# A change to a kernel

A Trainium2 kernel in Tile. Each change is traced through the code before it is run; then its result is given, and at the end why.

## The inputs

From the reference program:

~~~python
D_MODEL = 1024
BATCH = 1
SEQ = 1024
DEPTH = 1
MEM_LEN = 256
RET_HEADS = 8
RET_DK = 64
RET_DV = 64
RET_CHUNK = 128
RET_WIDTH = RET_HEADS * RET_DV
RET_THETA_BASE = 10000.0
DIFF_HEADS = 4
DIFF_DQK = 64
DIFF_DV = 2 * DIFF_DQK
DIFF_WIDTH = DIFF_HEADS * DIFF_DV
Q_BLOCK = 128
MIX_WIDTH = RET_WIDTH + DIFF_WIDTH
RET_QK_COLS = RET_HEADS * RET_DK
DIFF_QK_COLS = DIFF_HEADS * 2 * DIFF_DQK
IN_SIZES = (RET_QK_COLS, RET_QK_COLS, RET_WIDTH, RET_WIDTH, DIFF_QK_COLS, DIFF_QK_COLS, DIFF_WIDTH)
IN_COLS = 2 * RET_QK_COLS + 2 * RET_WIDTH + 2 * DIFF_QK_COLS + DIFF_WIDTH
XATTN_HEADS = 4
XATTN_DH = D_MODEL // XATTN_HEADS
FFN_HIDDEN = -(-(8 * D_MODEL) // (3 * 256)) * 256
EPS = 1e-6
kernel_name = "hymba_retention_diffattn_memxattn_swiglu"
_drawn_inputs = setup_inputs
def setup_inputs(seed: int = 0) -> dict:
    key = jax.random.key(seed)
    ks = jax.random.split(key, 24)
    f32 = jnp.float32
    def w(k, shape, fan_in):
        return jax.random.normal(k, shape, f32) * (fan_in ** -0.5)
    def gain(k, shape):
        return 1.0 + 0.02 * jax.random.normal(k, shape, f32)
    L = DEPTH
    return {
        "x": jax.random.normal(ks[0], (BATCH, SEQ, D_MODEL), f32),
        "mem": jax.random.normal(ks[1], (BATCH, MEM_LEN, D_MODEL), f32),
        "norm_mix": gain(ks[2], (L, D_MODEL)),
        "w_in": w(ks[3], (L, D_MODEL, IN_COLS), D_MODEL),
        "diff_q_gain": gain(ks[4], (L, DIFF_DQK)),
        "diff_k_gain": gain(ks[5], (L, DIFF_DQK)),
        "diff_lambda": 0.1 * jax.random.normal(ks[6], (L, 4, DIFF_DQK), f32),
        "diff_subln": gain(ks[7], (L, DIFF_DV)),
        "group_scale": gain(ks[8], (L, MIX_WIDTH)),
        "w_out": w(ks[9], (L, MIX_WIDTH, D_MODEL), MIX_WIDTH),
        "norm_x": gain(ks[10], (L, D_MODEL)),
        "norm_mem": gain(ks[11], (L, D_MODEL)),
        "xq": w(ks[12], (L, D_MODEL, D_MODEL), D_MODEL),
        "xkv": w(ks[13], (L, D_MODEL, 2 * D_MODEL), D_MODEL),
        "xq_gain": gain(ks[14], (L, XATTN_DH)),
        "xk_gain": gain(ks[15], (L, XATTN_DH)),
        "xo": w(ks[16], (L, D_MODEL, D_MODEL), D_MODEL),
        "norm_ffn": gain(ks[17], (L, D_MODEL)),
        "w_gate": w(ks[18], (L, D_MODEL, FFN_HIDDEN), D_MODEL),
        "w_up": w(ks[19], (L, D_MODEL, FFN_HIDDEN), D_MODEL),
        "w_down": w(ks[20], (L, FFN_HIDDEN, D_MODEL), FFN_HIDDEN),
    }
def setup_inputs(seed=0):
    import zlib
    import numpy as np
    out = dict(_drawn_inputs(seed))
    spreads = {}
    factors = {'diff_q_gain': 6.183,
     'diff_k_gain': 5.316,
     'diff_subln': 5.216,
     'group_scale': 4.805,
     'norm_x': 8.0,
     'norm_mem': 8.0,
     'xq_gain': 8.0,
     'xk_gain': 8.0,
     'norm_ffn': 13.698}
    for name, (base, spread) in spreads.items():
        noise = np.random.default_rng([zlib.crc32(name.encode()), seed]).standard_normal(out[name].shape)
        drawn = base * np.exp(spread * noise) if base else spread * noise
        out[name] = __import__('jax').numpy.asarray(drawn.astype(out[name].dtype))
    for name, factor in factors.items():
        out[name] = (out[name] * factor).astype(out[name].dtype)
    return out
~~~

## The kernel

This version passes the check below.

~~~python
from contextlib import ExitStack
import numpy as np
import concourse.bacc as bacc
import concourse.bass as bass
import concourse.tile as tile
from concourse import bass_utils, mybir
F32 = mybir.dt.float32
F32R = mybir.dt.float32r
I32 = mybir.dt.int32
AF = mybir.ActivationFunctionType
ALU = mybir.AluOpType
AX = mybir.AxisListType
P = 128
S = 1024
D = 1024
NT = 8
KB = 8
M = 256
HID = 2816
NH = HID // P
EPS = 1e-6
MAGIC = 0x5F3759DF
FFN_CHUNKS = [4, 4, 4, 4, 4, 2]
G_MIX, G_MEM, G_GS, G_SUB, G_DQ, G_DK, G_XQ, G_XK = 0, 8, 16, 24, 25, 26, 27, 29
NG = 31
U_RET, U_DIF, U_OUT, U_KV, U_XQ, U_XO, U_GU, U_DN = 0, 16, 28, 36, 52, 60, 68, 112
NU = 134
NW, NST, NT4, NH1, NH5, LEAD = 11, 3, 6, 12, 8, 4
TC = {}
PIN = True
AT_R = (0, 2, 3, 5)
AT_D = (0, 2, 3)
def body(ctx, tc, a, out):
    nc = tc.nc
    ve, sc, gp, sp = nc.vector, nc.scalar, nc.gpsimd, nc.sync
    class pe:
        @staticmethod
        def matmul(*args, **kw):
            return tc.keep_in_program_order(nc.tensor.matmul(*args, **kw))
        @staticmethod
        def transpose(*args, **kw):
            return tc.keep_in_program_order(nc.tensor.transpose(*args, **kw))
    cp = ctx.enter_context(tc.tile_pool(name="const", bufs=1))
    big = ctx.enter_context(tc.tile_pool(name="big", bufs=2))
    stp = ctx.enter_context(tc.tile_pool(name="stp", bufs=NST))
    up = ctx.enter_context(tc.tile_pool(name="up", bufs=NW))
    kvp = ctx.enter_context(tc.tile_pool(name="kvp", bufs=2))
    tp4 = ctx.enter_context(tc.tile_pool(name="tp4", bufs=NT4))
    sm = ctx.enter_context(tc.tile_pool(name="sm", bufs=2))
    drp = ctx.enter_context(tc.tile_pool(name="drp", bufs=1, space=bass.MemoryType.DRAM))
    ps_mm = ctx.enter_context(tc.tile_pool(name="ps_mm", bufs=2, space=bass.MemoryType.PSUM))
    ps_s = ctx.enter_context(tc.tile_pool(name="ps_s", bufs=2, space=bass.MemoryType.PSUM))
    ps_ms = ctx.enter_context(tc.tile_pool(name="ps_ms", bufs=2, space=bass.MemoryType.PSUM))
    def t4(name, dt=F32):
        return tp4.tile([P, 1024], dt, tag="t4", name=name)
    def kv8(name, dt=F32):
        return kvp.tile([P, 2, 1024], dt, tag="kv", name=name)
    def mm(name):
        return ps_mm.tile([P, 512], F32, tag="mm", name=name)
    def ms(name):
        return ps_ms.tile([P, 512], F32, tag="ms", name=name)
    def s2(name):
        return ps_s.tile([P, 1024], F32, tag="S", name=name)
    def small(n, tag, name):
        return sm.tile([P, n], F32, tag=tag, name=name)
    def bc(ap, n):
        return ap.unsqueeze(2).broadcast_to([ap.shape[0], ap.shape[1], n])
    def low(eng, dst, src, hi):
        eng.tensor_tensor(out=dst, in0=src, in1=hi.bitcast(F32), op=ALU.subtract)
    def raw(name):
        return stp.tile([P, 1024], F32, tag="st", name=name)
    def unit(i, name, eng=None, pool=None, heng=None, stage=raw, pin=False):
        st = stage(f"st_{name}")
        sp.dma_start(st, a["w"][i])
        hi, lo = ((pool or up).tile([P, 1024], F32R, tag="w", name=f"u{x}_{name}") for x in "hl")
        if heng is None:
            c = sc.copy(hi, st)
            if pin:
                tc.keep_in_program_order(c)
        else:
            heng.tensor_copy(hi, st)
        low(eng or gp, lo, st, hi)
        return hi, lo
    def mm3(ps, pairs, start=True, stop=True):
        n = len(pairs)
        for i, ((lh, ll), (rh, rl)) in enumerate(pairs):
            pe.matmul(ps, lh, rh, start=start and i == 0, stop=False)
            pe.matmul(ps, lh, rl, start=False, stop=False)
            pe.matmul(ps, ll, rh, start=False, stop=stop and i == n - 1)
    def mmf(ps, pairs):
        n = len(pairs)
        for i, (l, r) in enumerate(pairs):
            pe.matmul(ps, l, r, start=i == 0, stop=i == n - 1)
    def rsqrt(ss, n, mean, name):
        xh = small(32, "rs_x", f"rx_{name}")[:, :n]
        y = small(32, "rs_y", f"ry_{name}")[:, :n]
        w = small(32, "rs_w", f"rw_{name}")[:, :n]
        ve.tensor_scalar(out=xh, in0=ss, scalar1=-0.5 * mean, scalar2=-0.5 * EPS, op0=ALU.mult, op1=ALU.add)
        ve.tensor_scalar(out=ss, in0=ss, scalar1=mean, scalar2=EPS, op0=ALU.mult, op1=ALU.add)
        ve.tensor_scalar(out=y.bitcast(I32), in0=ss.bitcast(I32), scalar1=1, scalar2=None,
                         op0=ALU.logical_shift_right)
        ve.tensor_scalar(out=y.bitcast(I32), in0=y.bitcast(I32), scalar1=-1, scalar2=MAGIC,
                         op0=ALU.mult, op1=ALU.add)
        for it in range(3):
            if n == 1:
                ve.scalar_tensor_tensor(out=w, in0=y, scalar=xh, in1=y, op0=ALU.mult, op1=ALU.mult)
            else:
                ve.tensor_tensor(out=w, in0=y, in1=y, op=ALU.mult)
                ve.tensor_tensor(out=w, in0=w, in1=xh, op=ALU.mult)
            dst = ss if it == 2 else y
            ve.scalar_tensor_tensor(out=dst, in0=w, scalar=1.5, in1=y, op0=ALU.add, op1=ALU.mult)
    def halves(name):
        return [big.tile([P, KB, 2, 512], F32R, tag="A", name=f"{name}{h}") for h in range(2)]
    def tok(hv, k, t):
        ap = hv[t // 4]
        o = (t % 4) * P
        return ap[:, k, 0, o:o + P], ap[:, k, 1, o:o + P]
    p1 = ExitStack()
    c1 = p1.enter_context(tc.tile_pool(name="c1", bufs=1))
    h1p = p1.enter_context(tc.tile_pool(name="h1p", bufs=NH1))
    h5p = p1.enter_context(tc.tile_pool(name="h5p", bufs=NH5))
    uqp = p1.enter_context(tc.tile_pool(name="uqp", bufs=2))
    t4p = p1.enter_context(tc.tile_pool(name="t4p", bufs=3))
    def h1(name, dt=F32):
        return h1p.tile([P, 256], dt, tag="h1", name=name)
    def t4b(name):
        return t4p.tile([P, 1024], F32, tag="t4b", name=name)
    def h5(name):
        return h5p.tile([P, P], F32, tag="h5", name=name)
    def const(pool, name, shape, eng=gp):
        t = pool.tile(list(shape), F32, tag=name, name=name)
        eng.dma_start(t, a[name])
        return t
    gains = const(cp, "gains", (P, NG), eng=sc)
    lam_t = c1.tile([P, 384], F32, tag="lam", name="lam_t")
    lamv = lam_t[:, 0:256].rearrange("p (a d) -> p a d", a=4)
    sc.dma_start(lamv, a["lamv"])
    xT = halves("xT")
    order = [("d", 0), ("r", 0), ("d", 1), ("r", 1), ("d", 2), ("r", 2), ("d", 3), ("r", 3)]
    def load_part(kind, g, i):
        if kind == "r":
            return unit(U_RET + 4 * g + i, f"r{g}_{i}", eng=gp, pin=PIN)
        return unit(U_DIF + 3 * g + i, f"d{g}_{i}", pool=uqp if i == 0 else up, pin=PIN)
    xst, xnt = {}, {}
    def load_xT(q, j, stage):
        st = stage(f"xs{q}_{j}")
        xst[q, j] = st.rearrange("p (k t) -> p k t", k=4)
        sp.dma_start(xst[q, j], a["xT"][:, 4 * j:4 * j + 4, 256 * q:256 * q + 256])
        if q:
            g = bc(gains[:, G_MIX + 4 * j:G_MIX + 4 * j + 4], 256)
            tc.keep_in_program_order(gp.tensor_tensor(out=xst[q, j], in0=xst[q, j], in1=g, op=ALU.mult))
    def load_x(t, stage):
        xnt[t] = stage(f"x_{t}")
        sp.dma_start(xnt[t], a["x"][t])
    def split_x(q, j):
        s3 = xst.pop((q, j))
        hv, o = xT[q // 2], 256 * (q % 2)
        if q:
            hi, lo = (hv[:, 4 * j:4 * j + 4, x, o:o + 256] for x in range(2))
            sc.copy(hi, s3)
            low(ve, lo, s3, hi)
            return
        for i in range(4):
            k = 4 * j + i
            g = gains[:, G_MIX + k:G_MIX + k + 1]
            sc.activation(hv[:, k, 0, o:o + 256], s3[:, i], AF.Copy, scale=g)
            ve.scalar_tensor_tensor(out=hv[:, k, 1, o:o + 256], in0=s3[:, i], scalar=g,
                                    in1=hv[:, k, 0, o:o + 256].bitcast(F32), op0=ALU.mult, op1=ALU.subtract)
    rstd = cp.tile([P, NT], F32, tag="rstd", name="rstd")
    rstd2 = cp.tile([P, NT], F32, tag="rstd2", name="rstd2")
    def token_norm(q):
        for t in (2 * q, 2 * q + 1):
            xt = xnt.pop(t)
            sc.activation(xt, xt, AF.Square, accum_out=rstd[:, t:t + 1])
        sl = rstd[:, 2 * q:2 * q + 2]
        with tc.high_priority():
            rsqrt(sl, 2, 1.0 / D, f"x{q}")
        ve.tensor_tensor(out=rstd2[:, 2 * q:2 * q + 2], in0=sl, in1=sl, op=ALU.mult)
    w0 = [unit(U_DIF, "d0_0", eng=ve, pool=uqp)]
    for j in range(2):
        load_xT(0, j, raw)
        split_x(0, j)
    w0 += [unit(U_DIF + i, f"d0_{i}", eng=ve, heng=ve, stage=t4) for i in (1, 2)]
    ones = const(cp, "ones", (P, 3))
    ident = const(cp, "ident", (P, P))
    tab = const(c1, "tab", (P, NT, 2, 32))
    causal = const(c1, "causal", (P, P))
    zeta = const(c1, "zeta", (P, 8))
    load_xT(1, 0, t4)
    load_xT(1, 1, t4)
    for t in range(2):
        load_x(t, t4)
    load_xT(2, 0, raw)
    load_xT(2, 1, raw)
    load_x(2, raw)
    load_x(3, t4)
    load_xT(3, 0, t4)
    load_xT(3, 1, t4)
    for t in range(4, 8):
        load_x(t, t4 if t < 7 else raw)
    gx = cp.tile([P, 11], F32, tag="gx", name="gx")
    ve.tensor_scalar(out=gx[:, 0:4], in0=gains[:, G_GS:G_GS + 4], scalar1=0.5, scalar2=None, op0=ALU.mult)
    ve.tensor_scalar(out=gx[:, 4:8], in0=gains[:, G_GS + 4:G_GS + 8], scalar1=gains[:, G_SUB:G_SUB + 1],
                     scalar2=0.8, op0=ALU.mult, op1=ALU.mult)
    ve.tensor_scalar(out=gx[:, 8:9], in0=gains[:, G_DK:G_DK + 1], scalar1=0.125, scalar2=None, op0=ALU.mult)
    ve.tensor_scalar(out=gx[:, 9:11], in0=gains[:, G_XK:G_XK + 2], scalar1=1.0 / 16, scalar2=None, op0=ALU.mult)
    ve.tensor_tensor(out=gx[:, 9:11], in0=gx[:, 9:11], in1=gains[:, G_XQ:G_XQ + 2], op=ALU.mult)
    Rs = []
    for i in range(2):
        r = c1.tile([P, P], F32, tag=f"R{i}", name=f"R{i}")
        gp.memset(r, 0.0)
        Rs.append(r)
    mix_d = drp.tile([KB, P, S], F32, tag="mix", name="mix_d")
    mixT = [None, None]
    def to_mix(om, kb, gain):
        mx = []
        def half(h, last):
            pt = ms(f"mt_{kb}_{h}")
            for t in range(4):
                pe.transpose(pt[:, t * P:t * P + P], om[:, (4 * h + t) * P:(4 * h + t + 1) * P], ident)
            if last:
                sc.activation(mixT[h][:, kb, 0, :], pt, AF.Copy, scale=gain)
                ve.scalar_tensor_tensor(out=mixT[h][:, kb, 1, :], in0=pt, scalar=gain,
                                        in1=mixT[h][:, kb, 0, :].bitcast(F32), op0=ALU.mult, op1=ALU.subtract)
                return
            if h == 0:
                mx.append(t4(f"mx{kb}"))
            sc.activation(mx[0][:, 512 * h:512 * h + 512], pt, AF.Copy, scale=gain)
            if h == 1:
                sp.dma_start(mix_d[kb], mx[0])
        return [lambda last: half(0, last), lambda last: half(1, last)]
    log_g = np.log1p(-(2.0 ** (-5.0 - np.arange(8))))
    pend2, pend3 = [], []
    def cols(u, k, n, o=0, w=None):
        kk = 1024 // n
        b = n * (k % kk) + o
        w = n if w is None else w
        hi, lo = u[k // kk]
        return hi[:, b:b + w], lo[:, b:b + w]
    class Ret:
        def __init__(self, g, w):
            self.g, self.w = g, w
            self.msk = c1.tile([P, 2, P], F32, tag="msk", bufs=2, name=f"msk{g}")
            gp.dma_start(self.msk, a["msk"][:, g])
            self.xi = c1.tile([P, P], F32, tag="xi", bufs=2, name=f"xi{g}")
            gp.dma_start(self.xi, a["xi"][:, g])
            self.o, self.rg = t4b(f"ro{g}"), t4b(f"rg{g}")
            self.st = {}
        def gemm(self, t, i):
            if i == 0:
                self.ps = mm(f"g_r{self.g}_{t}")
            g, ps = self.g, self.ps
            mm3(ps, [(tok(xT, k, t), cols(self.w, k, 512)) for k in (2 * i, 2 * i + 1)], start=i == 0, stop=i == 3)
            if i < 3:
                return
            A, B, qk, v = (h1(f"r{x}{g}_{t}") for x in "ABqv")
            v = v[:, 0:P]
            self.st[t] = qk, v
            r32 = lambda ap: ap.rearrange("p (a b) -> p a b", b=32)
            src = r32(ps[:, 0:256])
            cosb = tab[:, t, 0:1, :].broadcast_to([P, 8, 32])
            sinb = tab[:, t, 1:2, :].broadcast_to([P, 8, 32])
            A, B, dst = r32(A), r32(B), r32(qk)
            ve.tensor_tensor(out=A, in0=src, in1=cosb, op=ALU.mult)
            ve.tensor_tensor(out=B, in0=src, in1=sinb, op=ALU.mult)
            gp.tensor_tensor(out=dst[:, 0::2, :], in0=A[:, 0::2, :], in1=B[:, 1::2, :], op=ALU.subtract)
            gp.tensor_tensor(out=dst[:, 1::2, :], in0=A[:, 1::2, :], in1=B[:, 0::2, :], op=ALU.add)
            sc.activation(v, ps[:, 256:384], AF.Copy, scale=rstd[:, t:t + 1])
            sc.activation(self.rg[:, t * P:t * P + P], ps[:, 384:512], AF.Copy, scale=rstd[:, t:t + 1])
        def e1(self, n):
            pass
        e3 = e1
        def m1(self, n):
            qk, v = self.st[n]
            nm = f"{self.g}_{n}"
            tp = ms(f"rt{nm}")
            pe.transpose(tp[:, 0:128], qk[:, 0:128], ident)
            pe.transpose(tp[:, 128:256], qk[:, 128:256], ident)
            self.qT, self.kT = h5(f"rqT{nm}"), h5(f"rkT{nm}")
            ve.tensor_tensor(out=self.qT, in0=tp[:, 0:128], in1=self.xi, op=ALU.mult)
            sc.copy(self.kT, tp[:, 128:256])
            if n < NT - 1:
                self.kz = h5(f"rkz{nm}")
                gp.tensor_tensor(out=self.kz.rearrange("p (h d) -> p h d", h=2),
                                 in0=qk[:, 128:256].rearrange("p (h d) -> p h d", h=2),
                                 in1=bc(zeta[:, 2 * self.g:2 * self.g + 2], 64), op=ALU.mult)
            pend2.append(lambda: self.m2(n))
            pend3.append(lambda: self.m3(n))
        def m2(self, n):
            nm = f"{self.g}_{n}"
            qk, v = self.st[n]
            self.sk = sk = s2(f"rsk{nm}")
            for h in range(2):
                q = slice(64 * h, 64 * h + 64)
                pe.matmul(sk[:, 512 * h:512 * h + P], self.kT[q, :], self.qT[q, :], start=True, stop=True)
            if n < NT - 1:
                pe.matmul(sk[:, 128:256], self.kz, v, start=True, stop=True)
            self.scm = h1(f"rsc{nm}").rearrange("p (h c) -> p h c", h=2)
            ve.tensor_tensor(out=self.scm, in0=sk.rearrange("p (h c) -> p h c", h=2)[:, :, 0:P], in1=self.msk,
                             op=ALU.mult)
        def m3(self, n):
            g = self.g
            qk, v = self.st.pop(n)
            sk = self.sk
            ops = ms(f"rop{g}_{n}")
            if n > 0:
                pe.matmul(ops[:, 0:128], self.qT, Rs[(n - 1) % 2], start=True, stop=False)
            for h in range(2):
                pe.matmul(ops[:, 64 * h:64 * h + 64], self.scm[:, h, :], v[:, 64 * h:64 * h + 64],
                          start=n == 0, stop=n == 0 or h == 1)
            if n < NT - 1:
                for h in range(2):
                    q = slice(64 * h, 64 * h + 64)
                    dst = Rs[n % 2][q, q]
                    kv = sk[q, 128 + 64 * h:192 + 64 * h]
                    if n == 0:
                        ve.tensor_copy(dst, kv)
                    else:
                        ve.scalar_tensor_tensor(out=dst, in0=Rs[(n - 1) % 2][q, q],
                                                scalar=float(np.exp(log_g[2 * g + h] * P)),
                                                in1=kv, op0=ALU.mult, op1=ALU.add)
            sc.copy(self.o[:, n * P:n * P + P], ops[:, 0:128])
            if n == NT - 1:
                self.finish()
        def finish(self):
            g, o, rg = self.g, self.o, self.rg
            ss = small(16, "ss16", f"rss{g}")
            p64 = lambda ap: ap.rearrange("p (a d) -> p a d", d=64)
            sqs = []
            def f0(last):
                sqs.append(t4(f"rsq{g}"))
                sc.activation(sqs[0], o, AF.Square)
                ve.tensor_reduce(out=ss, in_=p64(sqs[0]), axis=AX.X, op=ALU.add)
            def f1(last):
                sc.activation(sqs[0], rg, AF.Tanh, scale=0.5)
                rsqrt(ss, 16, 1.0 / 64, f"r{g}")
            def f2(last):
                ve.scalar_tensor_tensor(out=rg, in0=sqs[0], scalar=1.0, in1=rg, op0=ALU.add, op1=ALU.mult)
                gp.tensor_tensor(out=rg, in0=rg, in1=o, op=ALU.mult)
            def f3(last):
                ve.tensor_tensor(out=p64(o), in0=p64(rg), in1=bc(ss, 64), op=ALU.mult)
            fins.extend([f0, f1, f2, f3] + to_mix(o, g, gx[:, g:g + 1]))
    class Diff:
        def __init__(self, g, w):
            self.g, self.w = g, w
            self.kT = kv8(f"dkT{g}", F32R)
            self.kv = kvp.tile([P, NT, 2 * P], F32, tag="kv", name=f"dkv{g}")
            self.o = t4b(f"do{g}")
            self.q, self.ks, self.ss = {}, {}, {}
        def qgemm(self, p, i):
            w, g = self.w, self.g
            nm = f"{g}_{p}"
            if i == 0:
                self.psq = mm(f"q{nm}")
            ps = self.psq
            hv, o = xT[p // 2], 256 * (p % 2)
            mm3(ps[:, 0:256], [(cols(w[:1], k, 128), (hv[:, k, 0, o:o + 256], hv[:, k, 1, o:o + 256]))
                               for k in range(4 * i, 4 * i + 4)], start=i == 0, stop=i == 1)
            if i == 0:
                return
            gq = gains[:, G_DQ:G_DQ + 1]
            qh, ql, sq = h1(f"dqh{nm}", F32R), h1(f"dql{nm}", F32R), h1(f"dqs{nm}")
            sc.activation(qh, ps[:, 0:256], AF.Copy, scale=gq)
            sc.activation(sq, ps[:, 0:256], AF.Square)
            ve.scalar_tensor_tensor(out=ql, in0=ps[:, 0:256], scalar=gq, in1=qh.bitcast(F32),
                                    op0=ALU.mult, op1=ALU.subtract)
            self.q[p] = qh, ql, sq
        def kvgemm(self, t, k0, k1):
            if k0 == 0:
                self.ps = mm(f"kv{self.g}_{t}")
            mm3(self.ps[:, 0:256], [(tok(xT, k, t), cols(self.w[1:], k, 256)) for k in range(k0, k1)],
                start=k0 == 0, stop=k1 == KB)
        def gemm(self, t, i):
            if t % 2 == 0:
                if i < 2:
                    self.qgemm(t // 2, i)
                    return
                k0, k1 = 4 * (i - 2), 4 * (i - 1)
            else:
                k0, k1 = 2 * i, 2 * i + 2
            self.kvgemm(t, k0, k1)
            if i == 3:
                sc.copy(self.kv[:, t, :], self.ps[:, 0:256])
                self.ks[t] = self.kv[:, t, 0:P]
        def e1(self, t):
            g = self.g
            nm = f"{g}_{t}"
            kn = self.ks[t]
            sp_ = ms(f"dss{nm}")
            pe.matmul(sp_[:, 0:2], self.q[t // 2][2][:, (t % 2) * P:(t % 2) * P + P], ones[:, 0:2],
                      start=True, stop=True)
            ss = sm.tile([P, 4], F32, tag="dss", bufs=6, name=f"dsm{nm}")
            self.ss[t] = ss
            sk = h5(f"dks{nm}")
            sc.activation(sk, kn, AF.Square)
            p64 = lambda ap: ap.rearrange("p (a d) -> p a d", d=64)
            ve.tensor_reduce(out=ss[:, 0:2], in_=p64(sk), axis=AX.X, op=ALU.add)
            ve.tensor_copy(ss[:, 2:4], sp_[:, 0:2])
            ve.tensor_scalar(out=ss, in0=ss, scalar1=rstd2[:, t:t + 1], scalar2=None, op0=ALU.mult)
            rsqrt(ss, 4, 1.0 / 64, f"d{nm}")
            ve.tensor_scalar(out=ss, in0=ss, scalar1=rstd[:, t:t + 1], scalar2=None, op0=ALU.mult)
            ve.tensor_tensor(out=p64(kn), in0=p64(kn), in1=bc(ss[:, 0:2], 64), op=ALU.mult)
            v = self.kv[:, t, P:2 * P]
            gp.tensor_scalar(out=v, in0=v, scalar1=rstd[:, t:t + 1], scalar2=None, op0=ALU.mult)
        def e3(self, t):
            tp = ms(f"dkt{self.g}_{t}")
            pe.transpose(tp[:, 0:P], self.ks.pop(t), ident)
            dst = slice(P * t, P * t + P)
            gk = gx[:, 8:9]
            sc.activation(self.kT[:, 0, dst], tp[:, 0:P], AF.Copy, scale=gk)
            ve.scalar_tensor_tensor(out=self.kT[:, 1, dst], in0=tp[:, 0:P], scalar=gk,
                                    in1=self.kT[:, 0, dst].bitcast(F32), op0=ALU.mult, op1=ALU.subtract)
        def m1(self, i):
            g = self.g
            qh, ql, _ = self.q[i // 2]
            n = (i + 1) * P
            nm = f"{g}_{i}"
            e = i % 2
            rq = self.ss[i][:, 2:4]
            nmx, Z, rz, cf = (sm.tile([P, 2], F32, tag=x, bufs=3, name=f"{x}{nm}") for x in ("nmx", "Z", "rz", "cf"))
            pp = []
            for m in range(2):
                s = s2(f"s{nm}_{m}")
                q = slice(64 * m, 64 * m + 64)
                lq = (qh[q, e * P:e * P + P], ql[q, e * P:e * P + P])
                for c0 in range(0, n, 512):
                    c1_ = min(n, c0 + 512)
                    mm3(s[:, c0:c1_], [(lq, (self.kT[q, 0, c0:c1_], self.kT[q, 1, c0:c1_]))])
                ve.tensor_tensor(out=s[:, n - P:n], in0=s[:, n - P:n], in1=causal, op=ALU.add)
                ve.tensor_reduce(out=nmx[:, m:m + 1], in_=s[:, :n], axis=AX.X, op=ALU.max, negate=True)
                ve.tensor_tensor(out=nmx[:, m:m + 1], in0=nmx[:, m:m + 1], in1=rq[:, m:m + 1], op=ALU.mult)
                pt = t4(f"p{nm}_{m}")
                sc.activation(pt[:, :n], s[:, :n], AF.Exp, bias=nmx[:, m:m + 1], scale=rq[:, m:m + 1],
                              accum_out=Z[:, m:m + 1])
                pp.append(pt)
            ve.reciprocal(rz, Z)
            ve.scalar_tensor_tensor(out=cf[:, 0:1], in0=Z[:, 0:1], scalar=neglam, in1=rz[:, 1:2],
                                    op0=ALU.mult, op1=ALU.mult)
            p0, p1_ = pp
            ve.scalar_tensor_tensor(out=p0[:, :n], in0=p1_[:, :n], scalar=cf[:, 0:1], in1=p0[:, :n],
                                    op0=ALU.mult, op1=ALU.add)
            late2.append(lambda: self.m2(i, p0))
            late3.append(lambda: self.m3(i, rz))
        def m2(self, i, p0):
            nm = f"{self.g}_{i}"
            self.aT = t4(f"aT{nm}")
            for b in range(0, i + 1, 4):
                tp = ms(f"pt{nm}_{b}")
                nb = min(4, i + 1 - b)
                for j in range(nb):
                    pe.transpose(tp[:, j * P:j * P + P], p0[:, (b + j) * P:(b + j + 1) * P], ident)
                dst = self.aT[:, b * P:(b + nb) * P]
                if (b // 4 + i) % 2:
                    sc.copy(dst, tp[:, :nb * P])
                else:
                    ve.tensor_copy(dst, tp[:, :nb * P])
        def m3(self, i, rz):
            av = ms(f"av{self.g}_{i}")
            mmf(av[:, :P], [(self.aT[:, j * P:j * P + P], self.kv[:, j, P:2 * P]) for j in range(i + 1)])
            sc.activation(self.o[:, i * P:i * P + P], av[:, :P], AF.Copy, scale=rz[:, 0:1])
            if i == NT - 1:
                self.finish()
        def finish(self):
            g, o = self.g, self.o
            ss = small(16, "ss16", f"doss{g}")[:, :8]
            def f0(last):
                sq = t4(f"dosq{g}")
                sc.activation(sq, o, AF.Square)
                ve.tensor_reduce(out=ss, in_=sq.rearrange("p (a d) -> p a d", d=P), axis=AX.X, op=ALU.add)
            def f1(last):
                rsqrt(ss, 8, 1.0 / P, f"do{g}")
            def f2(last):
                o3 = o.rearrange("p (a d) -> p a d", d=P)
                ve.tensor_tensor(out=o3, in0=o3, in1=bc(ss, P), op=ALU.mult)
            fins.extend([f0, f1, f2] + to_mix(o, 4 + g, gx[:, 4 + g:5 + g]))
    class Mem:
        def __init__(self):
            self.h, self.l = ([t4(f"memT{x}{i}", F32R) for i in range(2)] for x in "hl")
            for j in range(2):
                st = raw(f"memTs{j}")
                sp.dma_start(st, a["memT"][:, 4 * j:4 * j + 4, :].rearrange("p k t -> p (k t)"))
                for i in range(4):
                    k = 4 * j + i
                    gm = gains[:, G_MEM + k:G_MEM + k + 1]
                    sl = slice(256 * i, 256 * i + 256)
                    sc.activation(self.h[j][:, sl], st[:, sl], AF.Copy, scale=gm)
                    ve.scalar_tensor_tensor(out=self.l[j][:, sl], in0=st[:, sl], scalar=gm,
                                            in1=self.h[j][:, sl].bitcast(F32), op0=ALU.mult, op1=ALU.subtract)
            self.rm = cp.tile([P, 2], F32, tag="rm", name="rm")
            for t in range(2):
                mt = t4(f"mem{t}")
                sp.dma_start(mt, a["mem"][t])
                sc.activation(mt, mt, AF.Square, accum_out=self.rm[:, t:t + 1])
            rsqrt(self.rm, 2, 1.0 / D, "m")
            self.kn = kv8("kn")
            self.vx = kv8("vx")
            self.ssk = small(8, "ssk", "ssk")
            self.u = {}
        def load(self, c):
            if c < 8:
                self.u[c] = [unit(U_KV + 2 * c + i, f"kv{c}_{i}", eng=ve if i else gp) for i in range(2)]
        def gemm(self, c, i):
            t, h = divmod(i, 2)
            if i == 0:
                self.load(c + 2)
            if h == 0:
                self.ps = mm(f"xkv_{c}_{t}")
            ps = self.ps
            b = lambda k: slice(256 * (k % 4) + t * P, 256 * (k % 4) + t * P + P)
            mm3(ps[:, 0:256], [((self.h[k // 4][:, b(k)], self.l[k // 4][:, b(k)]), cols(self.u[c], k, 256))
                               for k in range(4 * h, 4 * h + 4)], start=h == 0, stop=h == 1)
            if h == 0:
                return
            dst = (self.kn if c < 4 else self.vx)[:, t, 256 * (c % 4):256 * (c % 4) + 256]
            sc.activation(dst, ps[:, 0:256], AF.Copy, scale=self.rm[:, t:t + 1])
            if c < 4:
                sq = h1(f"ksq{c}_{t}")
                sc.activation(sq, dst, AF.Square, accum_out=self.ssk[:, 4 * t + c:4 * t + c + 1])
            if t == 0:
                return
            load_mix(c)
            if c == 3:
                rsqrt(self.ssk, 8, 1.0 / 256, "kx")
                for j in range(2):
                    k3 = self.kn[:, j].rearrange("p (h d) -> p h d", d=256)
                    ve.tensor_tensor(out=k3, in0=k3, in1=bc(self.ssk[:, 4 * j:4 * j + 4], 256), op=ALU.mult)
    fins, late2, late3 = [], [], []
    objs, ws = {}, {0: w0}
    mem = None
    def item(n):
        if n >= 64:
            return mem, n - 64
        gi = n // NT
        if gi not in objs:
            kind, g = order[gi]
            objs[gi] = (Ret if kind == "r" else Diff)(g, ws[gi])
        return objs[gi], n % NT
    def call(name, n):
        if 0 <= n < 64:
            o, t = item(n)
            getattr(o, name)(t)
    def gemm(n, parts=range(4)):
        for i in parts:
            o, t = item(n)
            if i == 0 and NT <= n < 56:
                gi = n // NT + 1
                kind = order[gi][0]
                at = AT_R if kind == "r" else AT_D
                if t in at:
                    j = at.index(t)
                    if True:
                        ws.setdefault(gi, []).append(load_part(*order[gi], j))
            o.gemm(t, i)
    kord = [g + (4 if kind == "d" else 0) for kind, g in order]
    def load_mix(i):
        if i >= len(kord) - 1:
            return
        kb = kord[i]
        st = raw(f"mixs{kb}")
        sp.dma_start(st, mix_d[kb])
        for h in range(2):
            sl = slice(512 * h, 512 * h + 512)
            sc.copy(mixT[h][:, kb, 0, :], st[:, sl])
            low(ve, mixT[h][:, kb, 1, :], st[:, sl], mixT[h][:, kb, 0, :])
    def run_fin(last=False):
        if fins:
            fins.pop(0)(last)
    def drain(lst):
        todo = list(lst)
        lst.clear()
        for f in todo:
            f()
    gemm(0, (0, 1))
    token_norm(0)
    gemm(0, (2, 3))
    split_x(1, 0)
    gemm(1, (0, 1))
    call("e1", 0)
    gemm(1, (2, 3))
    split_x(1, 1)
    gemm(2, (0, 1))
    call("e1", 1)
    token_norm(1)
    split_x(2, 0)
    gemm(2, (2, 3))
    split_x(2, 1)
    lp = lam_t[:, 256:384].rearrange("p (a d) -> p a d", a=2)
    lsum = small(2, "lsum", "lsum")
    neglam = cp.tile([P, 1], F32, tag="neglam", name="neglam")
    tc.keep_in_program_order(ve.tensor_tensor(out=lp, in0=lamv[:, 0::2, :], in1=lamv[:, 1::2, :], op=ALU.mult))
    ve.tensor_reduce(out=lsum, in_=lp, axis=AX.X, op=ALU.add)
    sc.activation(lsum, lsum, AF.Exp)
    ve.tensor_tensor(out=neglam, in0=lsum[:, 1:2], in1=lsum[:, 0:1], op=ALU.subtract)
    ve.tensor_scalar(out=neglam, in0=neglam, scalar1=-0.2, scalar2=None, op0=ALU.add)
    gemm(3)
    token_norm(2)
    split_x(3, 0)
    for n in range(64):
        if n + LEAD == 64:
            mixT[:] = halves("mix")
        if n == 60:
            mem = Mem()
            mem.load(0)
            mem.load(1)
        pend2[:], pend3[:] = late2, late3
        late2.clear()
        late3.clear()
        if n:
            call("m1", n)
        gemm(n + LEAD, (0,))
        call("e1", n + LEAD - (1 if n else 2))
        gemm(n + LEAD, (1,))
        if n == 0:
            call("e3", 0)
        call("e3", n + LEAD - (2 if n else 3))
        if n == 0:
            call("m1", n)
            split_x(3, 1)
            call("e1", 3)
            token_norm(3)
            gp.tensor_tensor(out=tab.rearrange("p t a b -> p t (a b)"), in0=tab.rearrange("p t a b -> p t (a b)"),
                             in1=bc(rstd, 64), op=ALU.mult)
            ws[1] = [load_part(*order[1], i) for i in range(4)]
        drain(pend2)
        gemm(n + LEAD, (2,))
        run_fin()
        gemm(n + LEAD, (3,))
        drain(pend3)
        if n == 0:
            call("e3", 2)
    while len(fins) > 2:
        run_fin(True)
    for n in range(64 + LEAD, 72):
        gemm(n)
        if n > 64 + LEAD:
            run_fin(True)
    kn, vx = mem.kn, mem.vx
    p1.close()
    bp = ctx.enter_context(tc.tile_pool(name="bp", bufs=1))
    xr = bp.tile([P, NT, D], F32, tag="B", name="xr")
    xnp = ctx.enter_context(tc.tile_pool(name="xnp", bufs=2))
    hfp = ctx.enter_context(tc.tile_pool(name="hfp", bufs=2))
    def add_res(t, c, ps):
        sl = xr[:, t, 512 * c:512 * c + 512]
        ve.tensor_tensor(out=sl, in0=ps, in1=sl, op=ALU.add)
    def xnp_tile(name):
        return xnp.tile([P, 1024], F32, tag="xn", name=name)
    def normed(dst, t, grow, name, pool=None):
        r = small(1, "rn", f"r_{name}")
        xn = (pool or xnp_tile)(f"xn_{name}")
        sc.activation(xn, xr[:, t, :], AF.Square, accum_out=r)
        rsqrt(r, 1, 1.0 / D, name)
        ve.scalar_tensor_tensor(out=xn, in0=xr[:, t, :], scalar=r, in1=grow, op0=ALU.mult, op1=ALU.mult)
        def fin(pool=None):
            hv, o = dst[t // 4], (t % 4) * P
            n = KB if pool is None else KB // 2
            for k0 in range(0, KB, n):
                pt = (pool or s2)(f"tr_{name}_{k0}")
                for k in range(n):
                    pe.transpose(pt[:, k * P:k * P + P], xn[:, (k0 + k) * P:(k0 + k + 1) * P], ident)
                p3 = pt.rearrange("p (k t) -> p k t", t=P)
                ks = slice(k0, k0 + n)
                sc.copy(hv[:, ks, 0, o:o + P], p3)
                low(ve, hv[:, ks, 1, o:o + P], p3, hv[:, ks, 0, o:o + P])
        return fin
    def gain_row(name):
        g = t4(name)
        sp.dma_start(g, a[name])
        return g
    grow = gain_row("g_x")
    hT = [None, None]
    mend = []
    def put(dst, name, t):
        if t % 4 == 0:
            dst[t // 4] = big.tile([P, KB, 2, 512], F32R, tag="A", name=f"{name}{t // 4}")
    for c in range(2):
        u = [unit(U_OUT + 4 * c + i, f"wo{c}_{i}", eng=ve if i % 2 else gp) for i in range(4)]
        for t in range(NT):
            ps = mm(f"wo_{c}_{t}")
            mm3(ps, [(tok(mixT, k, t), cols(u, k, 512)) for k in kord])
            xt = t4(f"xres_{c}_{t}")[:, 0:512]
            sp.dma_start(xt, a["x"][t][:, 512 * c:512 * c + 512])
            ve.tensor_tensor(out=xr[:, t, 512 * c:512 * c + 512], in0=ps, in1=xt, op=ALU.add)
            if c == 0:
                continue
            put(hT, "hT", t)
            mend.append(normed(hT, t, grow, f"x{t}", pool=t4 if t % 2 else None))
            if t == 3:
                mend.pop(0)(ms)
                mend.pop(0)(ms)
            elif t in (4, 5):
                mend.pop(0)(ms)
    h3 = [None, None]
    hd = {}
    def head(h):
        uq = [unit(U_XQ + 2 * h + i, f"xq{h}_{i}") for i in range(2)]
        uo = [unit(U_XO + 2 * h + i, f"xo{h}_{i}") for i in range(2)]
        vh = tp4.tile([P, 2, 2, 256], F32R, tag="t4", name=f"xv{h}")
        vsl = vx[:, :, 256 * h:256 * h + 256]
        sc.copy(vh[:, :, 0, :], vsl)
        low(gp, vh[:, :, 1, :], vsl, vh[:, :, 0, :])
        hd[h] = [uq, uo, vh, None]
    def head_k(h):
        kT = tp4.tile([P, 2, 2, 256], F32R, tag="t4", name=f"xkT{h}")
        tp = ms(f"xkt{h}")
        for i in range(2):
            for t in range(2):
                pe.transpose(tp[:, i * 256 + t * P:i * 256 + t * P + P],
                             kn[:, t, 256 * h + i * P:256 * h + i * P + P], ident)
        for i in range(2):
            gk = gx[:, 9 + i:10 + i]
            sc.activation(kT[:, i, 0, :], tp[:, i * 256:i * 256 + 256], AF.Copy, scale=gk)
            ve.scalar_tensor_tensor(out=kT[:, i, 1, :], in0=tp[:, i * 256:i * 256 + 256], scalar=gk,
                                    in1=kT[:, i, 0, :].bitcast(F32), op0=ALU.mult, op1=ALU.subtract)
        hd[h][3] = kT
    def two(ap):
        return ap.rearrange("p (i t) -> p i t", i=2)
    def part2(name, src):
        t = tp4.tile([P, 2, 2, 256], F32R, tag="t4", name=name)
        sc.copy(t[:, :, 0, :], src)
        low(ve, t[:, :, 1, :], src, t[:, :, 0, :])
        return t
    st = {}
    def xG(n):
        h, p = divmod(n, 4)
        if p == 0:
            head(h)
        uq = hd[h][0]
        hv, o = hT[p // 2], 256 * (p % 2)
        ps = s2(f"xq{n}")[:, 0:512]
        for i in range(2):
            mm3(ps[:, 256 * i:256 * i + 256],
                [(cols(uq, k, 256, i * P, P), (hv[:, k, 0, o:o + 256], hv[:, k, 1, o:o + 256])) for k in range(KB)])
        sq = hfp.tile([P, 512], F32, tag="xsq", bufs=1, name=f"xsq{n}")
        qT = part2(f"xqT{n}", two(ps))
        sc.activation(sq, ps, AF.Square)
        ve.tensor_tensor(out=sq[:, 0:256], in0=sq[:, 0:256], in1=sq[:, 256:512], op=ALU.add)
        st[n] = [qT, sq]
    def xR(n):
        qT, sq = st[n]
        sp_ = ms(f"xss{n}")
        for e in range(2):
            pe.matmul(sp_[:, e:e + 1], sq[:, e * P:e * P + P], ones[:, 2:3], start=True, stop=True)
        rq = small(2, "rq", f"rq{n}")
        ve.tensor_copy(rq, sp_[:, 0:2])
        rsqrt(rq, 2, 1.0 / 256, f"q{n}")
        st[n] = [qT, rq]
    def xS(n):
        h, p = divmod(n, 4)
        qT, rq = st[n]
        kT = hd[h][3]
        s = s2(f"xs{n}")
        for e in range(2):
            mm3(s[:, 256 * e:256 * e + 256],
                [((qT[:, i, 0, e * P:e * P + P], qT[:, i, 1, e * P:e * P + P]), (kT[:, i, 0, :], kT[:, i, 1, :]))
                 for i in range(2)])
        nmx, Z = small(2, "xnm", f"xm{n}"), small(2, "xZ", f"xZ{n}")
        ve.tensor_reduce(out=nmx, in_=two(s[:, 0:512]), axis=AX.X, op=ALU.max, negate=True)
        ve.tensor_tensor(out=nmx, in0=nmx, in1=rq, op=ALU.mult)
        pr = hfp.tile([P, 512], F32, tag="xp", bufs=1, name=f"xp{n}")
        for e in range(2):
            sc.activation(pr[:, 256 * e:256 * e + 256], s[:, 256 * e:256 * e + 256], AF.Exp,
                          bias=nmx[:, e:e + 1], scale=rq[:, e:e + 1], accum_out=Z[:, e:e + 1])
        ve.reciprocal(Z, Z)
        ve.tensor_tensor(out=two(pr), in0=two(pr), in1=bc(Z, 256), op=ALU.mult)
        st[n] = pr
    def xT_(n):
        pr = st[n]
        tp = ms(f"xpt{n}")
        for mt in range(2):
            for e in range(2):
                pe.transpose(tp[:, 256 * mt + e * P:256 * mt + e * P + P],
                             pr[:, 256 * e + mt * P:256 * e + mt * P + P], ident)
        st[n] = part2(f"xpT{n}", two(tp))
    def xO(n):
        pT, vh = st[n], hd[n // 4][2]
        ot = ms(f"xot{n}")
        for i in range(2):
            mm3(ot[:, 256 * i:256 * i + 256],
                [((vh[:, mt, 0, i * P:i * P + P], vh[:, mt, 1, i * P:i * P + P]), (pT[:, mt, 0, :], pT[:, mt, 1, :]))
                 for mt in range(2)])
        st[n] = part2(f"xoT{n}", two(ot))
    def xX(n, parts=range(4)):
        h, p = divmod(n, 4)
        oT, uo = st[n], hd[h][1]
        for e, c in [divmod(i, 2) for i in parts]:
            t = 2 * p + e
            ps = mm(f"xo{n}_{e}_{c}")
            mm3(ps, [((oT[:, i, 0, e * P:e * P + P], oT[:, i, 1, e * P:e * P + P]),
                      cols(uo[i:i + 1], 0, 1024, 512 * c, 512)) for i in range(2)])
            add_res(t, c, ps)
            if h == 3 and c == 1:
                put(h3, "h3T", t)
                mend.append(normed(h3, t, hd["g"], f"f{t}"))
    mend.pop(0)(mm)
    xG(0)
    mend.pop(0)(mm)
    head_k(0)
    xR(0)
    mend.pop(0)(mm)
    for n in range(15):
        old = list(mend)
        mend.clear()
        xS(n)
        xG(n + 1)
        if n == 11:
            hd["g"] = gain_row("g_ffn")
        xT_(n)
        if n == 0:
            old[0](mm)
        else:
            for i in range(2):
                if old:
                    old[i]()
                xX(n - 1, (2 * i,))
                if i:
                    xR(n + 1)
                xX(n - 1, (2 * i + 1,))
        if n == 0:
            xR(n + 1)
        if n % 4 == 3:
            head_k(n // 4 + 1)
        xO(n)
    xS(15)
    xX(14, (0, 1))
    mend.pop(0)()
    xX(14, (2, 3))
    xT_(15)
    mend.pop(0)()
    j0 = 0
    for ci, cn in enumerate(FFN_CHUNKS):
        gts, ugs = [None] * cn, {}
        def gate_up(jj, h, mid={}):
            j = j0 + jj
            if h == 0:
                ugs[jj] = [unit(U_GU + 2 * j + i, f"gu{j}_{i}") for i in range(2)]
                if jj < 2:
                    kvt = kv8(f"gT{j}", F32R)
                    gts[jj] = (kvt[:, 0], kvt[:, 1])
                else:
                    gts[jj] = (t4(f"gTh{j}", F32R), t4(f"gTl{j}", F32R))
            ug, gt = ugs[jj], gts[jj]
            ps = s2(f"gu{j}_{h}")
            for i in range(4):
                if i in mid:
                    mid[i]()
                ks = range(4 * (i % 2), 4 * (i % 2) + 4)
                mm3(ps[:, 512 * (i // 2):512 * (i // 2) + 512],
                    [(cols(ug[i // 2:i // 2 + 1], k, P), (h3[h][:, k, 0, :], h3[h][:, k, 1, :])) for k in ks],
                    start=i % 2 == 0, stop=i % 2 == 1)
            sl = t4(f"sl{j}_{h}")[:, 0:512]
            hs = slice(512 * h, 512 * h + 512)
            sc.activation(sl, ps[:, 0:512], AF.Silu)
            ve.tensor_tensor(out=sl, in0=ps[:, 512:1024], in1=sl, op=ALU.mult)
            sc.copy(gt[0][:, hs], sl)
            low(gp, gt[1][:, hs], sl, gt[0][:, hs])
        if ci == 0:
            gate_up(0, 0, {2: lambda: xO(15)})
            for i in range(2):
                mend.pop(0)(mm)
                xX(15, (2 * i, 2 * i + 1))
            gate_up(1, 0, {2: lambda: mend.pop(0)(mm), 3: lambda: mend.pop(0)(mm)})
            gate_up(0, 1)
            gate_up(1, 1)
        for jj in range(0 if ci else 2, cn):
            gate_up(jj, 0)
            gate_up(jj, 1)
        wd = [unit(U_DN + j0 + i, f"dn{j0 + i}") for i in range(cn)]
        for t in range(NT):
            for c in range(2):
                ps = mm(f"dn{ci}_{t}_{c}")
                mm3(ps, [((gts[i][0][:, t * P:t * P + P], gts[i][1][:, t * P:t * P + P]),
                          cols(wd[i:i + 1], 0, 1024, 512 * c, 512))
                         for i in range(cn)])
                add_res(t, c, ps)
                if ci == len(FFN_CHUNKS) - 1:
                    sp.dma_start(out[t][:, 512 * c:512 * c + 512], xr[:, t, 512 * c:512 * c + 512])
        j0 += cn
def consts():
    f = np.float32
    half = 32
    inv = f(1.0) / (f(10000.0) ** np.linspace(0.0, 1.0, half, dtype=f))
    ang = np.arange(S, dtype=f)[:, None] * inv.astype(f)[None, :]
    tab = np.stack([np.cos(ang.astype(np.float64)), np.sin(ang.astype(np.float64))], axis=1)
    tab = tab.reshape(NT, P, 2, half).transpose(1, 0, 2, 3)
    log_g = np.log1p(-(2.0 ** (-5.0 - np.arange(8))))
    i = np.arange(P)
    xi = np.exp(log_g[:, None] * (i + 1.0))
    xi = np.repeat(xi.reshape(4, 2, 1, P), 64, axis=2).reshape(4, P, P).transpose(1, 0, 2)
    zeta = (np.exp(log_g[:, None] * (127.0 - i)) / 8).T
    msk = np.where(i[None, :, None] <= i[None, None, :], np.exp(-log_g[:, None, None] * (i[None, :, None] + 1.0)), 0.0) / 8
    msk = msk.reshape(4, 2, P, P).transpose(2, 0, 1, 3)
    causal = np.where(i[None, :] <= i[:, None], 0.0, -1e30)
    ones = np.stack([i < 64, i >= 64, i >= 0], axis=1)
    r = {"tab": tab, "xi": xi, "zeta": zeta, "msk": msk, "ident": np.eye(P), "causal": causal, "ones": ones}
    return {k: np.ascontiguousarray(v, dtype=f) for k, v in r.items()}
def layout(x, mem, norm_mix, w_in, diff_q_gain, diff_k_gain, diff_lambda, diff_subln, group_scale, w_out,
           norm_x, norm_mem, xq, xkv, xq_gain, xk_gain, xo, norm_ffn, w_gate, w_up, w_down):
    r = consts()
    x = x[0]
    mem = mem[0]
    r["x"] = x.reshape(NT, P, D)
    r["xT"] = x.T.reshape(KB, P, S).transpose(1, 0, 2)
    r["mem"] = mem.reshape(2, P, D)
    r["memT"] = mem.T.reshape(KB, P, M).transpose(1, 0, 2)
    w = w_in[0]
    cut = lambda o, c, i: w[:, o + c * i:o + c * i + c]
    def units(m):
        n = m.shape[1]
        kk = 1024 // n
        return m.reshape(KB // kk, kk, P, n).transpose(0, 2, 1, 3).reshape(KB // kk, P, 1024)
    u = []
    for g in range(4):
        u.append(units(np.concatenate([cut(512 * s, 128, g) for s in range(4)], axis=1)))
    for g in range(4):
        u.append(units(cut(2048, 128, g)))
        u.append(units(np.concatenate([cut(2560, 128, g), cut(3072, 128, g)], axis=1)))
    for c in range(2):
        u.append(units(w_out[0][:, 512 * c:512 * c + 512]))
    for c in range(8):
        u.append(units(xkv[0][:, 256 * c:256 * c + 256]))
    for c in range(4):
        u.append(units(xq[0][:, 256 * c:256 * c + 256]))
    u.append(xo[0].reshape(KB, P, D))
    for j in range(NH):
        for m in (w_gate[0], w_up[0]):
            u.append(units(m[:, j * P:j * P + P]))
    u.append(w_down[0].reshape(NH, P, D))
    r["w"] = np.concatenate(u)
    assert r["w"].shape == (NU, P, 1024)
    col = lambda v: v.reshape(-1, P).T
    dup = lambda v: np.concatenate([v, v])[:, None]
    r["gains"] = np.concatenate([col(norm_mix[0]), col(norm_mem[0]), col(group_scale[0]), col(diff_subln[0]),
                                 dup(diff_q_gain[0]), dup(diff_k_gain[0]), col(xq_gain[0]), col(xk_gain[0])], axis=1)
    r["g_x"] = np.broadcast_to(norm_x[0], (P, D))
    r["g_ffn"] = np.broadcast_to(norm_ffn[0], (P, D))
    r["lamv"] = np.broadcast_to(diff_lambda[0][None], (P, 4, 64))
    return {k: np.ascontiguousarray(v) for k, v in r.items()}
def build(arrays):
    nc = bacc.Bacc("TRN2", target_bir_lowering=False, num_devices=1)
    aps = {k: nc.dram_tensor(f"in_{k}_dram", v.shape, mybir.dt.from_np(v.dtype), kind="ExternalInput").ap()
           for k, v in arrays.items()}
    out = nc.dram_tensor("out_0_dram", (NT, P, D), F32, kind="ExternalOutput").ap()
    with tile.TileContext(nc, **TC) as tc:
        with ExitStack() as ctx:
            body(ctx, tc, aps, out)
    return nc
def kernel(**inputs):
    arrays = layout(**{k: np.asarray(v) for k, v in inputs.items()})
    nc = build(arrays)
    if not nc.is_finalized():
        nc.finalize()
    feed = {f"in_{k}_dram": v for k, v in arrays.items()}
    r = bass_utils.run_bass_kernel_spmd(nc, [feed], core_ids=[0])
    return r.results[0]["out_0_dram"].reshape(1, S, D)
~~~

## The check

Each version is built for the chip and then run in the instruction-level simulator with its race detector on. The run must end, and the outputs must be finite and agree with the reference within bounds. A version can fail by a data race, a semaphore race, a deadlock, NaN or inf, wrong values, a read of memory that it has not written, or a refusal by the build. The simulator fills memory that was never written with NaN and refuses most reads of bytes that still belong to an earlier tile. Tile gives a tile its slot at its first write; tiles of one tag take their slots in the order in which the code first writes them, while other ready work may be reordered; a deadlock over slots is found when the kernel is built. The race detector takes semaphore waits and drains, with what follows from them, as order. Queue order serves between TensorE's matmuls and transposes, except in the row-tile case below; on another engine it does not order a compute instruction's write after an earlier compute instruction's read, whatever the distance. It also counts as data races, when nothing orders them, two engines on one PSUM bank and 32-partition quadrant, reads included; two matmuls from different row tiles of one tiling mode into one bank and quadrant; and two Pool instructions in which different Q7 cores both read or both write the same 16 partitions, the cores being counted from each operand's start partition. A wait on an engine's compute instruction covers its earlier compute instructions. Most reads of SBUF or PSUM bytes last written under another tensor's name are refused, padding included.

## Change 1, to the kernel above

~~~diff
--- before.py
+++ after.py
@@ -419,13 +419,16 @@
             rq = self.ss[i][:, 2:4]
             nmx, Z, rz, cf = (sm.tile([P, 2], F32, tag=x, bufs=3, name=f"{x}{nm}") for x in ("nmx", "Z", "rz", "cf"))
             pp = []
+            ss_ = [s2(f"s{nm}_{m}") for m in range(2)]
+            for c0 in range(0, n, 512):
+                c1_ = min(n, c0 + 512)
+                for i in range(3):
+                    for m in range(2):
+                        q = slice(64 * m, 64 * m + 64)
+                        pe.matmul(ss_[m][:, c0:c1_], (qh, qh, ql)[i][q, e * P:e * P + P],
+                                  self.kT[q, (0, 1, 0)[i], c0:c1_], start=i == 0, stop=i == 2)
             for m in range(2):
-                s = s2(f"s{nm}_{m}")
-                q = slice(64 * m, 64 * m + 64)
-                lq = (qh[q, e * P:e * P + P], ql[q, e * P:e * P + P])
-                for c0 in range(0, n, 512):
-                    c1_ = min(n, c0 + 512)
-                    mm3(s[:, c0:c1_], [(lq, (self.kT[q, 0, c0:c1_], self.kT[q, 1, c0:c1_]))])
+                s = ss_[m]
                 ve.tensor_tensor(out=s[:, n - P:n], in0=s[:, n - P:n], in1=causal, op=ALU.add)
                 ve.tensor_reduce(out=nmx[:, m:m + 1], in_=s[:, :n], axis=AX.X, op=ALU.max, negate=True)
                 ve.tensor_tensor(out=nmx[:, m:m + 1], in0=nmx[:, m:m + 1], in1=rq[:, m:m + 1], op=ALU.mult)
@@ -498,7 +501,7 @@
             self.u = {}
         def load(self, c):
             if c < 8:
-                self.u[c] = [unit(U_KV + 2 * c + i, f"kv{c}_{i}", eng=ve if i else gp) for i in range(2)]
+                self.u[c] = [unit(U_KV + 2 * c + i, f"kv{c}_{i}", eng=ve if i else gp, pin=c < 1) for i in range(2)]
         def gemm(self, c, i):
             t, h = divmod(i, 2)
             if i == 0:
@@ -612,7 +615,8 @@
         gemm(n + LEAD, (1,))
         if n == 0:
             call("e3", 0)
-        call("e3", n + LEAD - (2 if n else 3))
+        if n == 0:
+            call("e3", 1)
         if n == 0:
             call("m1", n)
             split_x(3, 1)
@@ -626,13 +630,12 @@
         run_fin()
         gemm(n + LEAD, (3,))
         drain(pend3)
-        if n == 0:
-            call("e3", 2)
+        call("e3", n + LEAD - 2)
     while len(fins) > 2:
         run_fin(True)
     for n in range(64 + LEAD, 72):
         gemm(n)
-        if n > 64 + LEAD:
+        if n > 65 + LEAD:
             run_fin(True)
     kn, vx = mem.kn, mem.vx
     p1.close()
@@ -685,10 +688,7 @@
                 continue
             put(hT, "hT", t)
             mend.append(normed(hT, t, grow, f"x{t}", pool=t4 if t % 2 else None))
-            if t == 3:
-                mend.pop(0)(ms)
-                mend.pop(0)(ms)
-            elif t in (4, 5):
+            if t in (3, 4, 5, 6):
                 mend.pop(0)(ms)
     h3 = [None, None]
     hd = {}
@@ -796,8 +796,8 @@
     xG(0)
     mend.pop(0)(mm)
     head_k(0)
+    mend.pop(0)(mm)
     xR(0)
-    mend.pop(0)(mm)
     for n in range(15):
         old = list(mend)
         mend.clear()
@@ -816,11 +816,11 @@
                 if i:
                     xR(n + 1)
                 xX(n - 1, (2 * i + 1,))
-        if n == 0:
-            xR(n + 1)
         if n % 4 == 3:
             head_k(n // 4 + 1)
         xO(n)
+        if n == 0:
+            xR(n + 1)
     xS(15)
     xX(14, (0, 1))
     mend.pop(0)()
~~~

### Trace

1. The diff, hunk by hunk.
 - `Diff.m1`: both `s2` tiles (tag "S", 2 slots of 2 banks) are named first. The matmuls run over `c0`, then a new `for i in range(3)`, then `m`, alternating the row halves 0-63 and 64-127.
 - `Mem.load`: `pin=c < 1` on the scalar copy that makes `hi`.
 - `e3` calls: at n = 0 the early calls stay 0 and 1. Every trip ends with `call("e3", n + LEAD - 2)`.
 - Tail `run_fin`: the condition becomes `n > 65 + LEAD`.
 - w_out loop: `mend.pop(0)(ms)` once at each of t = 3, 4, 5, 6.
 - `xR(0)` moves behind a `mend` pop, and `xR(1)` moves behind `xO(0)`.

2. `m1`, PSUM. Could alternating row tiles meet in one bank? Each `s2` tile is [128, 1024] fp32, 4 KiB per partition, so two whole banks. `ss_[0]` takes only lhs partitions 0-63 and `ss_[1]` only 64-127. The pool sum is 2 + 4 + 2 = 8 banks. The two row tiles always write different banks, so the rule the Trainium skill gives for row tiles (no two of them in one PSUM bank at once) is kept.

3. `m1`, accumulation. For each tile and chunk the order is (qh, kT0) with start, (qh, kT1), then (ql, kT0) with stop. This is the same trio as `mm3`. A chunk is at most 512 columns, one bank, and the group interleaved with it lives in other banks, so no start flag clears a foreign partial sum.

4. `m1`, names. The method is `def m1(self, i)`, where `i` is the query block, and the added loop is `for i in range(3)` in the same function scope. Which later lines read `i`? `qh, ql, _ = self.q[i // 2]`, `n = (i + 1) * P`, `nm`, `e = i % 2` and `rq = self.ss[i][:, 2:4]` are all evaluated before the loop, so they keep the block index. After the loop `i` is 2 on every call. Two lines follow: `late2.append(lambda: self.m2(i, p0))` and `late3.append(lambda: self.m3(i, rz))`. Both closures look up `m1`'s `i`, which is 2 by the time they run.

5. First trip, n = 0, group ("d", 0), block 0. n inside `m1` is 128. The exponential writes `pt[:, :n]`, that is columns 0-127 of each t4 tile. The combination writes `p0[:, :n]`, again columns 0-127. Nothing else writes p0.
 At loop trip n = 1, `pend2[:] = late2` and `drain(pend2)` call `m2(2, p0)`. There `range(0, 3, 4)` gives b = 0 and `nb = min(4, 3) = 3`. The transposes read `p0[:, 0:128]`, `p0[:, 128:256]` and `p0[:, 256:384]`.
 The last two ranges were never written under the name p0_0_0. The t4 tag has six slots, and the earlier x, xT and weight staging tiles took them all and filled all 1024 columns. Those bytes therefore still belong to an earlier tile.

6. Does another line make that read legal? The block has no full-width write of p0: `accum_out=Z` goes elsewhere, and the causal add writes PSUM only. With the right index, block 0 would transpose one block only. The read depends on Python values alone, so every schedule has it. Block 1 (n = 256) likewise reads columns 256-383 unwritten.

7. Middle and last blocks. Block 2 is right by coincidence. Blocks 3 to 7 transpose only three of their 4 to 8 blocks, which drops probability mass. `m3(2, rz)` always stores to `self.o[:, 256:384]`, so seven eighths of `o` are never written.
 `if i == NT - 1: self.finish()` never fires for a Diff group, so `to_mix` never runs and `mix_d[4]` to `mix_d[7]` are never stored. `load_mix` later reads them from DRAM. These are later faults of the same cause, wrong values and unwritten reads together.

8. Could a slot cycle stop the build earlier? Per block, p0, p1 and aT are still taken in the former order, with `aT` first written by `m2`. Missing Diff finishes only remove requests, t4 and ms ones among them. `run_fin` is guarded by `if fins`. Diff's `o` has writers and no reader, so nothing holds it longer. No cycle appears. The `aT` name repeats ("aT0_2"), and the printed lines show no rule on repeated names.

9. `e3` moves. Does `m1(n)` still find its keys? `m1(0)` needs kT block 0, and `call("e3", 0)` precedes it. Trip 0 ends with e3(2), after `call("e1", n + LEAD - 2)` = e1(2). `m1(1)` needs blocks 0 and 1, done in trip 0. Trip 1 ends with e3(3); e1(3) ran in trip 0. In general e3(n + 2) closes trip n, and `m1(n + 2)` comes two trips later. Trip 61 does e3(63). All keys are in place in time.

10. Tail `run_fin`. The `while` leaves 2 functions, and n = 70 and 71 run them, ahead of `p1.close()`. The count matches.

11. `mend`. Eight are appended and four popped (t = 3 to 6). Three pops with `mm` and `old[0]` make eight. xnp has 2 slots: normed(4) needs fin 0 (popped at t = 3), and normed(6) needs fin 2 (popped at t = 5). hT[0] replaces a mixT half only after the matmuls of t = 3 that read it. This closes.

12. `xR` moves. `xsq` has one slot. `xR(1)` at the end of trip 0 still reads it before `xG(2)` writes it, and `st[1]` is set by `xG(1)`. `xS(1)` in trip 1 finds rq. The `pin` hunk only fixes an order in which the code already writes.

13. Weighing. The reordered matmuls are sound in PSUM, and the moved calls hold. The rebinding of `i` is certain on all schedules, and it is met in the first attention block: `m2` transposes columns 128-383 of a tile of which only 0-127 were written. Wrong values and the unwritten DRAM read come later. The forecast is a refused read of bytes the p0 tile never wrote.

Verdict before the run: it reads memory that it has not written, or goes out of bounds (chance of passing: 2 in 100).

### Result

The version produced NaN or inf.

~~~text
NonfiniteError: mix_d_202 has 131072 nan elements, 100%
~~~

## Trying a fix

Steps 4 and 7 found this fault, the rebinding of `i` in `Diff.m1`. The 131072 NaN elements of `mix_d_202`, 100%, are 128 x 1024: one whole slab `mix_d[kb]`, as `load_mix` reads it. The added loop needs its own variable; the alternation can stay.

~~~diff
--- before.py
+++ after.py
@@ -423,9 +423,9 @@
             for c0 in range(0, n, 512):
                 c1_ = min(n, c0 + 512)
-                for i in range(3):
+                for j in range(3):
                     for m in range(2):
                         q = slice(64 * m, 64 * m + 64)
-                        pe.matmul(ss_[m][:, c0:c1_], (qh, qh, ql)[i][q, e * P:e * P + P],
-                                  self.kT[q, (0, 1, 0)[i], c0:c1_], start=i == 0, stop=i == 2)
+                        pe.matmul(ss_[m][:, c0:c1_], (qh, qh, ql)[j][q, e * P:e * P + P],
+                                  self.kT[q, (0, 1, 0)[j], c0:c1_], start=j == 0, stop=j == 2)
             for m in range(2):
                 s = ss_[m]
~~~

With `j` for the product, both closures see the block index again, so all blocks of `o` are written, `finish` fires at block 7 and every slab is stored before `load_mix`. No tile or instruction is added. The risk is a second fault now reached: the paired `s2` tiles take both slots before either is read, and the restored finishes take t4 and `ms` slots beside the moved `e3` calls. Counting those slots shows no cycle, so a pass is likely. Chance of passing: 91 in 100.

The patched version passed the check.

The run confirms that renaming the added loop's variable suffices for the check; the patched version was not run on a chip. The patch cures the fault: each closure again gets its own block index, and no order is added. The try's "No tile or instruction is added" holds only against the change as it was meant: beside the failing version, the patch brings back the instructions and tiles of the four Diff finishes, and the transposes and products that blocks 3 to 7 lacked. Its "every slab is stored before `load_mix`" holds for the seven slabs that `load_mix` reads; slab 3 is never stored, since the last group's `to_mix` writes `mixT` directly. It gives up nothing of the change. Copying `i` before the loop and passing the copy to both closures would also serve. The kept hunks passed together; none was tested alone.

## Why change 1 failed

The rule that decides the case is Python's: a `for` loop inside a function rebinds a parameter of the same name.

Before the change, the index `i` of the matmul loop was local to `mm3`, so `m1` never rebound its own.

A chip would be harmed: the output projection would use DRAM that this kernel never wrote (not run).

The trace in hindsight. Step 4 decided the case, and step 7 had the reported path, from the missing stores to the read in `load_mix`.

Step 13 is false in "The forecast is a refused read of bytes the p0 tile never wrote": the run reports NaN in `mix_d`. Its "Wrong values and the unwritten DRAM read come later" ranked the reported read second. The printed `m2(2, p0)` does ask for columns 128-383, but the result names no refusal there and does not say why.

Step 8's finding of no slot cycle held: the build gave a program. The patched version has none of the faults of steps 5 to 7, and it keeps the matmul order and call moves cleared in steps 2, 3 and 9 to 12.

To carry over. When a change adds a loop or an assignment to a function that builds deferred lambdas, for instance by moving a helper's loop inline, check whether it rebinds a name that they or later lines still read with its old value, and follow that name to every guard, such as `i == NT - 1`, that triggers a store.
